# A change to a kernel

A Trainium2 kernel in Tile for eight cores. Each change is traced through the code before it is run; then its result is given, and at the end why.

## The inputs

From the reference program:

~~~python
D_MODEL = 1024
BATCH = 1
SEQ = 2048
DEPTH = 1
CTX_LEN = 256
GRID_W = 64
D_INNER = 2 * D_MODEL
W_POOL = D_INNER // 2
W_SSD = D_INNER - W_POOL
POOL_WINDOWS = (2, 4, 8, 16)
N_POOL_GROUPS = len(POOL_WINDOWS)
POOL_GROUP_W = W_POOL // N_POOL_GROUPS
SSD_HEADDIM = 64
SSD_HEADS = W_SSD // SSD_HEADDIM
SSD_GROUPS = 4
SSD_HEADS_PER_GROUP = SSD_HEADS // SSD_GROUPS
D_STATE = 128
D_CONV = 4
CONV_LEFT = D_CONV // 2
CHUNK = 128
N_DIR = 2
GN = SSD_GROUPS * D_STATE
CONV_DIM = W_SSD + 2 * GN
OFF_POOL_Z = W_POOL
OFF_SSD_Z = 2 * W_POOL
OFF_XBC = 2 * W_POOL + W_SSD
OFF_DT = OFF_XBC + CONV_DIM
PROJ_DIM = OFF_DT + N_DIR * SSD_HEADS
EPS = 1e-6
kernel_name = "hybrid_pool_ssd_prefix_dit_block"
_first_inputs = setup_float32
_narrow_inputs = setup_float32
~~~

The reference program's inputs, by name, type and shape, before any split over the cores:

~~~text
x: bfloat16 [1, 2048, 1024]
c: bfloat16 [1, 1024]
ctx: bfloat16 [1, 256, 1024]
c_ctx: bfloat16 [1024]
norm_w: bfloat16 [1, 1024]
w_ada: bfloat16 [1, 1024, 3072]
b_ada: bfloat16 [1, 3072]
w_in: bfloat16 [1, 1024, 5152]
conv_w: bfloat16 [1, 4, 2048]
conv_b: bfloat16 [1, 2048]
a_log: bfloat16 [1, 2, 16]
dt_bias: bfloat16 [1, 2, 16]
d_skip: bfloat16 [1, 16]
ssd_norm_w: bfloat16 [1, 1024]
pool_w: bfloat16 [1, 4, 256, 256]
pool_scale: bfloat16 [1, 1024]
w_out: bfloat16 [1, 2048, 1024]
final_norm_w: bfloat16 [1024]
~~~

## The kernel

This version passes the check below. Parts that the changes do not touch are left out, as marked.

~~~python
import ml_dtypes
import numpy as np
from concourse import bass, mybir
from concourse.libnrt import PhysicalAddress, get_dma_mask_from_physical, logical_to_physical_core_id
BF = mybir.dt.bfloat16
F32 = mybir.dt.float32
AF = mybir.ActivationFunctionType
OP = mybir.AluOpType
G8 = [list(range(8))]
ALL = ("core_a", "core_b", "hbm")
GRP = ("core_a", "core_b")
EPS = 1e-6
def input_shard_spec():
    return {
        "ctx": (None, ALL, None),
        "w_ada": (None, None, ALL),
        "b_ada": (None, ALL),
        "a_log": (None, None, GRP),
        "dt_bias": (None, None, GRP),
        "d_skip": (None, GRP),
        "pool_w": (None, GRP, None, "hbm"),
        "pool_scale": (None, ALL),
    }
def _tables():
    i = np.arange(128)
    ident = np.eye(128)
    uf = (i[:, None] <= i[None, :]).astype(np.float32)
    ub = (i[:, None] >= i[None, :]).astype(np.float32)
    cb = np.concatenate([ident, uf, ub], 1).astype(ml_dtypes.bfloat16)
    cf = np.concatenate([ident, uf, ub], 1).astype(np.float32)
    def box(n, w):
        m = np.zeros((n, n))
        for t in range(n):
            lo, hi = max(t - w // 2, 0), min(t + w - w // 2, n)
            m[lo:hi, t] = 1.0 / (hi - lo)
        return m
# ... lines 37 to 47 left out
def kernel(tc, ins, outs):
    nc = tc.nc
    out = outs[0]
    V, S, P, T = nc.vector, nc.scalar, nc.gpsimd, nc.tensor
    cb_np, cf_np, pool_np, hm_np = _tables()
    cb_d = nc.inline_tensor(cb_np, name="cb_table")
    cf_d = nc.inline_tensor(cf_np, name="cf_table")
    pool_d = nc.inline_tensor(pool_np, name="pool_table")
    half_d = nc.inline_tensor(hm_np, name="half_table")
    pid = nc.partition_id()
# ... lines 58 to 63 left out
    with contextlib.ExitStack() as es:
        big = es.enter_context(tc.tile_pool(name="big", bufs=1))
        sb = es.enter_context(tc.tile_pool(name="sb", bufs=1))
        dr = es.enter_context(tc.tile_pool(name="dr", bufs=1, space=bass.MemoryType.DRAM))
        ps = es.enter_context(tc.tile_pool(name="ps", bufs=1, space=bass.MemoryType.PSUM))
        def mm_ps(name="mm"):
            return ps.tile([128, 512], F32, name=name, tag="mm", bufs=4)
        def tr_ps(name="tr", dt=BF, n=1024):
            return ps.tile([128, n], dt, name=name, tag="tr", bufs=2)
        def sm_ps(name="sm"):
            return ps.tile([128, 512], F32, name=name, tag="sm", bufs=2)
        xc = big.tile([32, 1024], BF, name="xc", offset=130144)
        nc.sync.dma_start(out=xc[:], in_=ins["ctx"][0])
        rows1 = big.tile([27, 128], BF, name="rows1", offset=147552)
        S.dma_start(out=rows1[0:8, :], in_=ins["c"][0].rearrange("(k p) -> k p", p=128))
        S.dma_start(out=rows1[8:16, :], in_=ins["c_ctx"][:].rearrange("(k p) -> k p", p=128))
        S.dma_start(out=rows1[16:24, :], in_=ins["norm_w"][0].rearrange("(k p) -> k p", p=128))
        S.dma_start(out=rows1[24:27, :], in_=ins["b_ada"][0].rearrange("(k p) -> k p", p=128))
        cb = sb.tile([128, 384], BF, name="cb")
        nc.sync.dma_start(out=cb[:], in_=cb_d[:])
        xi = [big.tile([128, 1024], BF, name=f"xi{q}", offset=52800 + 2048 * q) for q in range(2)]
        for q in range(2):
            nc.sync.dma_start(out=xi[q][:], in_=x_in[0, bass.ds(pid * 128 + q * 1024, 128), :])
        wada = big.tile([128, 8, 384], BF, name="wada", offset=124000)
        nc.sync.dma_start(out=wada[:], in_=ins["w_ada"][0].rearrange("(k p) c -> p k c", p=128))
        warm = sb.tile([1, 8], F32, name="warm")
        V.memset(warm[:], 0.0)
        S.activation(warm[:], warm[:], AF.Silu)
        ident = cb[:, 0:128]
        cf = big.tile([128, 384], F32, name="cf", offset=144480)
        wu = big.tile([128, 8, 256], BF, name="wu", offset=115808)
        wraw = big.tile([128, 8, 904], BF, name="wraw", offset=66560)
        dtb_in = sb.tile([1, 8], BF, name="dtb_in")
        nc.sync.dma_start(out=dtb_in[:], in_=ins["dt_bias"][:].rearrange("a d h -> a (d h)"))
        al_in = sb.tile([128, 8], BF, name="al_in")
        nc.sync.dma_start(out=al_in[:], in_=ins["a_log"][:].rearrange("a d h -> (a d h)").partition_broadcast(128))
        dsk_in = sb.tile([128, 4], BF, name="dsk_in")
        nc.sync.dma_start(out=dsk_in[:], in_=ins["d_skip"][0].partition_broadcast(128))
        hmask = sb.tile([128, 2], F32, name="hmask")
        nc.sync.dma_start(out=hmask[:], in_=half_d[bass.ds(half * 128, 128), :])
        nc.sync.dma_start(out=cf[:], in_=cf_d[:])
        w_k = w_in[0].rearrange("(k p) c -> p k c", p=128)
        wdt32 = big.tile([128, 8, 32], BF, name="wdt32", offset=147040)
# ... lines 107 to 110 left out
        rows2 = big.tile([21, 128], BF, name="rows2", offset=147808)
# ... lines 112 to 116 left out
        P.dma_start(out=rows2[8:12, :], in_=cw[:, bass.ds(g * 128 + 1024, 128)])
        P.dma_start(out=rows2[12:16, :], in_=cw[:, bass.ds(g * 128 + 1536, 128)])
# ... lines 119 to 127 left out
        P.dma_start(out=rows2[20:21, :], in_=ins["pool_scale"][:])
        nwr = sb.tile([128, 256], BF, name="nwr")
        P.dma_start(
            out=nwr[:], in_=ins["ssd_norm_w"][0, bass.ds(g * 256, 256)].partition_broadcast(128)
        )
        cbr = sb.tile([128, 256], BF, name="cbr")
        V.memset(cbr[:], 0.0)
        P.dma_start(out=cbr[0:1, :], in_=cbias[bass.ds(g * 256, 256)].rearrange("(j p) -> j p", j=1))
        nc.sync.dma_start(out=wraw[:, :, 648:776], in_=w_k[:, :, bass.ds(g * 128 + 4608, 128)])
        wlin = big.tile([128, 2, 128], BF, name="wlin", offset=146528)
        ptab = sb.tile([128, 384], BF, name="ptab")
        ones_f = big.tile([128, 128], F32, name="ones_f", offset=146016)
        P.memset(ones_f[:], 1.0)
        ones_b = sb.tile([128, 128], BF, name="ones_b")
        P.memset(ones_b[:], 1.0)
        t1 = tr_ps("t1")
        T.transpose(t1[:, 0:27], rows1[:], ident[0:27, 0:27])
        cols1 = sb.tile([128, 27], F32, name="cols1")
        V.tensor_copy(cols1[:], t1[:, 0:27])
        silc = sb.tile([128, 2, 8], BF, name="silc")
# ... lines 148 to 158 left out
        modo = sb.tile([128, 3, 2], F32, name="modo")
# ... lines 160 to 165 left out
        hms = big.tile([128, 9, 8, 132], BF, name="hms", offset=148576)
        hcT = big.tile([128, 8, 32], BF, name="hcT", offset=65088)
        junk = [big.tile([128, 1024], BF, name=f"junk{q}", offset=o) for q, o in ((0, 63040), (1, 140384))]
        xn = [big.tile([128, 1024], BF, name=f"xn{q}", offset=56896 + 2048 * q) for q in range(3)]
        ss = [sb.tile([128, 1], F32, name=f"ss{q}") for q in range(3)]
        rs = [sb.tile([128, 1], F32, name=f"rs{q}") for q in range(3)]
        def rsqrt(dst, x, n=2):
            np_, w = x.shape[0], x.shape[1]
            uid[0] += 1
            hx = sb.tile([128, w], F32, name=f"rq_h{uid[0]}", tag=f"rq_h{w}", bufs=2)
            y = sb.tile([128, w], F32, name=f"rq_y{uid[0]}", tag=f"rq_y{w}", bufs=2)
            t = sb.tile([128, w], F32, name=f"rq_t{uid[0]}", tag=f"rq_t{w}", bufs=2)
# ... lines 178 to 181 left out
            for i in range(n):
# ... lines 183 to 187 left out
                V.scalar_tensor_tensor(dst if i == n - 1 else y, t, 1.5, y, OP.add, OP.mult)
        def norm_rows(src, dst, np_, j):
            if j == 0:
                V.scalar_tensor_tensor(
                    junk[1][0:np_, :], src, 1.0 / 1024.0, src, OP.mult, OP.mult, accum_out=ss[j][0:np_, :]
                )
            else:
                S.activation(junk[0][0:np_, :], src, AF.Square, scale=1.0 / 32.0, accum_out=ss[j][0:np_, :])
            V.tensor_scalar(ss[j][0:np_, :], ss[j][0:np_, :], EPS, None, OP.add)
            rsqrt(rs[j][0:np_, :], ss[j][0:np_, :])
            V.tensor_scalar(dst, src, rs[j][0:np_, :], None, OP.mult)
# ... lines 199 to 224 left out
        modv = sb.tile([128, 24, 2], F32, name="modv")
        hmA = big.tile([128, 8, 8, 132], BF, name="hmA", offset=0)
        hmB = big.tile([128, 8, 8, 132], BF, name="hmB", offset=16896)
        hmc = big.tile([128, 8, 8, 32], BF, name="hmc", offset=132192)
        with tc.collective(
            replica_groups=G8, shared_outs=[modv[:], hmA[:], hmc[:]], sems=3, stream="in"
        ) as cc:
# ... lines 232 to 248 left out
            )
            cc.wait_inc(cc.sems[0], i0, acquire=[modv[:]])
            cc.wait_inc(cc.sems[1], i1, acquire=[hmc[:]])
            cc.wait_inc(cc.sems[2], i2, acquire=[hmA[:]])
        sh_b = sb.tile([128, 8, 2], BF, name="sh_b")
        V.tensor_copy(sh_b[:], modv[:, 0:8, :])
        A = sb.tile([128, 2, 8], F32, name="A")
        for c_ in range(2):
            V.scalar_tensor_tensor(A[:, c_, :], modv[:, 8:16, c_], 1.0, cols1[:, 16:24], OP.add, OP.mult)
        V.tensor_copy(
            wraw[:, :, 0:8].rearrange("p k (d h) -> p k d h", d=2),
            wdt32[:].rearrange("p k (d h) -> p k d h", d=2)[:, :, :, bass.ds(g * 4, 4)],
        )
        wctx = big.tile([128, 8, 384], BF, name="wctx", offset=81024)
        wdtc = big.tile([128, 8, 8], BF, name="wdtc", offset=148064)
        wlat = big.tile([128, 8, 904], BF, name="wlat", offset=101344)
        V.tensor_tensor(
            wdtc[:], wraw[:, :, 0:8], A[:, 1, :].unsqueeze(2).broadcast_to([128, 8, 8]), OP.mult
        )
        for k in range(8):
            S.activation(wctx[:, k, :], wraw[:, k, 264:648], AF.Copy, scale=A[:, 1, k : k + 1])
        S.dma_start(out=wu[:], in_=w_k[:, :, bass.ds(g * 256, 256)])
        S.dma_start(out=wlin[:], in_=ins["pool_w"][0, 0].rearrange("(k p) c -> p k c", p=128))
        S.dma_start(out=wraw[:, :, 776:904], in_=w_k[:, :, bass.ds(pid * 128 + 1024, 128)])
        S.dma_start(out=ptab[:], in_=pool_d[bass.ds(g * 128, 128), :])
        wo = big.tile([128, 16, 1024], BF, name="wo", offset=33792)
        wo_d = ins["w_out"][0].rearrange("(k p) c -> p k c", p=128)
        for j in range(8):
            S.dma_start(out=wo[:, j * 2 : j * 2 + 2, :], in_=wo_d[:, j * 2 : j * 2 + 2, :])
        hmn = big.tile([128, 8, 256], BF, name="hmn", offset=136288)
        V.tensor_copy(hmn[:].rearrange("p k (r t) -> p r k t", r=8), hmc[:])
        for k in range(8):
            V.tensor_scalar(wlat[:, k, 0:264], wraw[:, k, 0:264], A[:, 0, k : k + 1], None, OP.mult)
        for k in range(8):
            V.tensor_scalar(wlat[:, k, 264:776], wraw[:, k, 264:776], A[:, 0, k : k + 1], None, OP.mult)
        bcol_ps = sm_ps("bcol_ps")
        ccols = [264, 392, 520, 648, 776]
        for j, c0 in enumerate(ccols):
            for k in range(8):
                T.matmul(
                    bcol_ps[:, j * 2 : j * 2 + 2],
                    wraw[:, k, c0 : c0 + 128],
                    sh_b[:, k, :],
                    start=(k == 0),
                    stop=(k == 7),
                )
        bcol = sb.tile([128, 5, 2], F32, name="bcol")
        V.tensor_copy(bcol[:], bcol_ps[:, 0:10])
        brow_ps = sm_ps("brow_ps")
        for c0, n, c_, o0 in ((0, 8, 0, 0), (0, 8, 1, 8), (8, 256, 0, 16)):
            for k in range(8):
                T.matmul(
                    brow_ps[0:1, o0 : o0 + n],
                    sh_b[:, k, c_ : c_ + 1],
                    wraw[:, k, c0 : c0 + n],
                    start=(k == 0),
                    stop=(k == 7),
                )
        brow_zs = sb.tile([128, 264], BF, name="brow_zs")
        V.memset(brow_zs[:], 0.0)
        V.tensor_copy(brow_zs[0:1, 8:264], brow_ps[0:1, 16:272])
        dtrow = sb.tile([1, 2, 8], F32, name="dtrow")
        V.tensor_tensor(
            dtrow[:],
            brow_ps[0:1, 0:16].rearrange("p (c m) -> p c m", c=2),
            dtb_in[:].unsqueeze(1).broadcast_to([1, 2, 8]),
            OP.add,
        )
        dtb_ps = sm_ps("dtb_ps")
        T.matmul(dtb_ps[:, 0:16], ones_f[0:1, :], dtrow[:].rearrange("p c m -> p (c m)"), start=True, stop=True)
        dtb = sb.tile([128, 2, 8], F32, name="dtb")
        V.tensor_copy(dtb[:], dtb_ps[:, 0:16])
        hal = sb.tile([128, 8, 4], BF, name="hal")
        P.tensor_copy(hal[:, :, 0:2], hmA[:, 7, :, 128:130])
        P.tensor_copy(hal[:, :, 2:3], hmA[:, 0, :, 130:131])
        t2 = tr_ps("t2")
        T.transpose(t2[:, 0:21], rows2[:], ident[0:21, 0:21])
        cols2 = sb.tile([128, 21], F32, name="cols2")
        V.tensor_copy(cols2[:], t2[:, 0:21])
        diag = big.tile([128, 16, 128], BF, name="diag", offset=97248)
        dcol = [[k * 2 for k in range(4)], [k * 2 + 1 for k in range(4)], [8, 9, 10, 11], [12, 13, 14, 15]]
        for ti in range(4):
            for k in range(4):
                j = dcol[ti][k]
                V.tensor_scalar(diag[:, ti * 4 + k, :], ident, cols2[:, j : j + 1], None, OP.mult)
        cbcol = [cols2[:, 16 + ti : 17 + ti] for ti in range(4)]
        diagd = sb.tile([128, 4, 128], BF, name="diagd")
        dsk = sb.tile([128, 4], F32, name="dsk")
        V.tensor_copy(dsk[:], dsk_in[:])
        for h in range(4):
            V.tensor_scalar(diagd[:, h, :], ident, dsk[:, h : h + 1], None, OP.mult)
        a8 = sb.tile([128, 8], F32, name="a8")
        grow = sb.tile([128, 1024], BF, name="grow")
        for kk in range(2):
            gp = mm_ps("gp")
            for k in range(4):
                dg = big.tile([128, 128], BF, name=f"dg{kk}{k}", offset=142432 + 256 * (k % 2))
                V.tensor_scalar(dg[:], ident, modv[:, 16 + kk * 4 + k, 0:1], None, OP.mult)
                T.matmul(gp[:, k * 128 : k * 128 + 128], ones_b[:], dg[:], start=True, stop=True)
            S.copy(grow[:, kk * 512 : kk * 512 + 512], gp[:])
        uT = [big.tile([128, 1027], BF, name=f"uT{t}", offset=87296 + 2080 * t) for t in range(4)]
        uTc = [big.tile([128, 259], BF, name=f"uTc{t}", offset=95616 + 544 * t) for t in range(3)]
        for t in range(3):
            P.memset(uTc[t][:, 0:2], 0.0)
            P.memset(uTc[t][:, 258:259], 0.0)
            pc = mm_ps("pc")
            for k in range(8):
                T.matmul(
                    pc[:, 0:256],
                    wctx[:, k, t * 128 : t * 128 + 128],
                    hmn[:, k, :],
                    start=(k == 0),
                    stop=(k == 7),
                )
            V.tensor_scalar(uTc[t][:, 2:258], pc[:, 0:256], bcol[:, t, 1:2], None, OP.add)
        dtv = sb.tile([128, 10, 8], F32, name="dtv")
        zs = sb.tile([128, 8, 256], BF, name="zs")
        for i in range(10):
            pz = mm_ps("pz")
            for k in range(8):
                if i < 2:
                    T.matmul(
                        pz[:, 0:8], hmn[:, k, i * 128 : i * 128 + 128], wdtc[:, k, :], start=(k == 0), stop=(k == 7)
                    )
                else:
                    T.matmul(
                        pz[:, 0:264], hmA[:, i - 2, k, 0:128], wlat[:, k, 0:264], start=(k == 0), stop=False
                    )
            if i >= 2:
                T.matmul(pz[:, 0:264], ones_b[:], brow_zs[:], start=False, stop=True)
            V.tensor_tensor(dtv[:, i, :], pz[:, 0:8], dtb[:, 1 if i < 2 else 0, :], OP.add)
            if i >= 2:
                S.activation(zs[:, i - 2, :], pz[:, 8:264], AF.Silu)
        dta = sb.tile([128, 10, 8], F32, name="dta")
        e_ = sb.tile([128, 10, 8], F32, name="e_")
        lg = sb.tile([128, 10, 8], F32, name="lg")
        po = sb.tile([128, 10, 8], F32, name="po")
        mk = sb.tile([128, 10, 8], mybir.dt.uint32, name="mk")
        dt = sb.tile([128, 10, 8], F32, name="dt")
        adt = sb.tile([128, 10, 8], F32, name="adt")
# ... lines 389 to 406 left out
        ac = sb.tile([128, 20, 8], F32, name="ac")
        V.tensor_copy(ac[:], ac_ps[:, 0:160])
        tot = ac[:, 10:20, :]
        dcy = sb.tile([128, 10, 8], F32, name="dcy")
        S.activation(dcy[:], tot, AF.Exp)
        tmp = sb.tile([128, 10, 8], F32, name="tmp")
        wst = sb.tile([128, 10, 8], F32, name="wst")
# ... lines 414 to 417 left out
        tots = sb.tile([128, 8, 8], F32, name="tots")
        V.tensor_copy(tots[:, :, 0:4], tot[:, 9:1:-1, 0:4])
        V.tensor_copy(tots[:, :, 4:8], tot[:, 2:10, 4:8])
        aft = sb.tile([128, 9, 8], F32, name="aft")
# ... lines 422 to 425 left out
        wend = sb.tile([128, 8, 8], F32, name="wend")
        V.tensor_tensor(wend[:, :, 0:4], aft[:, 7::-1, 0:4], wst[:, 2:10, 0:4], OP.mult)
        V.tensor_tensor(wend[:, :, 4:8], aft[:, 0:8, 4:8], wst[:, 2:10, 4:8], OP.mult)
        lnd = sb.tile([128, 8, 8], F32, name="lnd")
        acl = sb.tile([128, 8, 8], F32, name="acl")
        V.tensor_scalar(lnd[:], dt[:, 2:10, :], 1e-38, None, OP.max)
        S.activation(lnd[:], lnd[:], AF.Ln)
        V.tensor_tensor(acl[:], ac[:, 2:10, :], lnd[:], OP.subtract)
        acT_ps = ps.tile([128, 512], F32, name="acT_ps", tag="sm", bufs=2)
        T.transpose(acT_ps[0:64, 0:128], ac[:, 2:10, :].rearrange("p c m -> p (c m)"), cf[:, 0:128])
        acT = sb.tile([64, 128], F32, name="acT")
        V.tensor_copy(acT[:], acT_ps[0:64, 0:128])
        eaT = big.tile([64, 128], BF, name="eaT", offset=148192)
        S.activation(eaT[:], acT[:], AF.Exp)
        ea_d = dr.tile([64, 128], BF, name="ea_d")
        nc.sync.dma_start(out=ea_d[:], in_=eaT[:])
        ac_d = dr.tile([64, 128], F32, name="ac_d")
        nc.sync.dma_start(out=ac_d[:], in_=acT[:])
        for j in range(16):
            V.tensor_tensor(wo[:, j, :], wo[:, j, :], grow[:], OP.mult)
        P.tensor_copy(hms[:, 8, 0, 131:132], wo[:, 15, 0:1])
        with tc.collective(replica_groups=G8, shared_outs=[hmB[:]], sems=1, stream="in2") as cc:
            i3 = cc.remote_dma_broadcast_einops(
                hmB[:].rearrange("p r k t -> p r (k t)"),
# ... lines 450 to 490 left out
        SC = [big.tile([128, 2, 8, 128], BF, name=f"SC{i}", offset=sc_o[i]) for i in range(8)]
        ar_o = [132192, 136288, 140384, 144480, 148576, 87296, 91392, 132192]
        segs = {}
        def decay(i):
            AR = big.tile([128, 8, 128], F32, name=f"AR{i}", offset=ar_o[i])
            nc.sync.dma_start(
                out=AR[:].rearrange("p m l -> p (m l)"),
                in_=ac_d[i * 8 : i * 8 + 8, :].rearrange("m l -> (m l)").partition_broadcast(128),
            )
            nc.sync.dma_start(
                out=SC[i][:, 1].rearrange("p m l -> p (m l)"),
                in_=ea_d[i * 8 : i * 8 + 8, :].rearrange("m l -> (m l)").partition_broadcast(128),
            )
            for m in range(8):
                V.tensor_scalar(
                    AR[:, m, :], AR[:, m, :], acl[:, i, m : m + 1], lnd[:, i, m : m + 1], OP.subtract, OP.min
                )
            segs[i] = AR
        def decay_exp(i):
            S.activation(SC[i][:, 0], segs[i][:], AF.Exp, bias=zc[:])
        for i in range(5):
            decay(i)
        BT = sb.tile([128, 10, 128], BF, name="BT")
        CT = sb.tile([128, 8, 128], BF, name="CT")
        xt = sb.tile([128, 10, 256], BF, name="xt")
        Bt = sb.tile([128, 10, 128], BF, name="Bt")
        def conv_ch(t, src, o, n, dst):
            pv = mm_ps("pv")
            for k in range(4):
                T.matmul(pv[:, 0:n], diag[:, t * 4 + k, :], src[:, o + k : o + k + n], start=(k == 0), stop=(k == 3))
            S.activation(dst, pv[:, 0:n], AF.Silu, bias=cbcol[t])
        def conv_tok(src, o, i):
            pv = mm_ps("pvt")
            for t in range(2):
# ... lines 525 to 548 left out
        for j in range(2):
# ... lines 550 to 552 left out
            V.tensor_copy(Bt[:, j * 5 : j * 5 + 5, :], tb[:, 0:640])
        def weigh(eng, dst, i, w):
            eng.tensor_tensor(
                dst.rearrange("p (d h c) -> p d h c", d=2, h=4),
                xt[:, i, :].rearrange("p (h c) -> p h c", h=4).unsqueeze(1).broadcast_to([128, 2, 4, 64]),
                w.rearrange("p (d h) -> p d h", d=2).unsqueeze(3).broadcast_to([128, 2, 4, 64]),
                OP.mult,
            )
        xw = [
            big.tile([128, 512], BF, name=f"xw{i}", offset=(119904 + 1024 * i if i < 2 else 152672 + 1024 * (i - 2)))
            for i in range(10)
        ]
        for i in range(10):
            weigh(P if i >= 2 else V, xw[i][:], i, wst[:, i, :])
        hctx = sb.tile([128, 512], F32, name="hctx")
        def bcast8(ap):
            return ap.unsqueeze(2).broadcast_to([128, 8, 64])
        def v8(ap):
            return ap.rearrange("p (m c) -> p m c", m=8)
        with tc.high_priority():
            for s_ in range(2):
# ... lines 574 to 578 left out
                else:
                    dcx = sb.tile([128, 8], F32, name="dcx")
# ... lines 581 to 584 left out
            wsel = sb.tile([128, 8, 4], F32, name="wsel")
            asel = sb.tile([128, 4], F32, name="asel")
# ... lines 587 to 589 left out
            for i in range(8):
                xe = big.tile([128, 256], BF, name=f"xe{i}", offset=162912 + 512 * (i % 2))
# ... lines 592 to 598 left out
            htmp = sb.tile([128, 256], F32, name="htmp")
            esel = sb.tile([128, 256], BF, name="esel")
# ... lines 601 to 607 left out
            ercv = big.tile([128, 8, 256], BF, name="ercv", offset=119904)
# ... lines 609 to 613 left out
        for k in range(8):
            V.tensor_scalar(wlat[:, k, 776:904], wraw[:, k, 776:904], A[:, 0, k : k + 1], None, OP.mult)
        zp = sb.tile([128, 2048], BF, name="zp")
        def nat(a, n):
            return half * (2 * n) + n * a if a < 2 else (1 - half) * (2 * n) + n * (a - 2)
        for a in range(4):
            src = hmA if a < 2 else hmB
            pz = mm_ps("pzp")
            for k in range(8):
                T.matmul(
                    pz[:],
                    wlat[:, k, 776:904],
                    src[:, 4 * (a % 2) : 4 * (a % 2) + 4, k, 0:128],
                    start=(k == 0),
# ... lines 628 to 630 left out
        wuT = big.tile([128, 2, 1024], BF, name="wuT", offset=119904)
# ... lines 632 to 638 left out
        wul = big.tile([128, 8, 128], BF, name="wul", offset=160864)
        for kk in range(2):
# ... lines 641 to 656 left out
        vA = big.tile([128, 16, 128], BF, name="vA", offset=115808)
        for b in range(4):
            src, r0 = (hmA if b < 2 else hmB), (b % 2) * 4
            pv = mm_ps("pva")
            for j in range(4):
                for k in range(8):
# ... lines 663 to 668 left out
                    )
            S.copy(vA[:, b * 4 : b * 4 + 4, :], pv[:])
        zc = sb.tile([128, 1], F32, name="zc")
        V.tensor_scalar(zc[:], zp[:, bass.ds(nat(3, 512), 1)], 0.0, 0.0, OP.min, OP.max)
        for i in range(5):
            decay_exp(i)
# ... lines 675 to 677 left out
        def masked(i):
            gps = sm_ps("gps")
            T.matmul(gps[:, 0:128], BT[:, 2 + i, :], CT[:, i, :], start=True, stop=True)
            Gm = big.tile([128, 2, 128], BF, name=f"Gm{i}", offset=163936 + 512 * (i % 2))
            V.tensor_tensor(
                Gm[:],
                gps[:, 0:128].unsqueeze(1).broadcast_to([128, 2, 128]),
                cb[:, 128:384].rearrange("p (d l) -> p d l", d=2),
                OP.mult,
            )
            sv = SC[i][:, 0].rearrange("p (d h) l -> p d h l", d=2)
            V.tensor_tensor(sv, sv, Gm[:].unsqueeze(2).broadcast_to([128, 2, 4, 128]), OP.mult)
            (P if i >= 4 else V).tensor_tensor(
                SC[i][:, 1], SC[i][:, 1], CT[:, i : i + 1, :].broadcast_to([128, 8, 128]), OP.mult
            )
        dcp = sb.tile([128, 8, 8], F32, name="dcp")
        V.tensor_copy(dcp[:, :, 0:4], dcy[:, 2:10, 0:4])
        V.tensor_copy(dcp[:, :, 4:8], dcy[:, 9:1:-1, 4:8])
        hb = big.tile([128, 8, 512], BF, name="hb", offset=144480)
        with tc.high_priority():
            hcur = sb.tile([128, 512], F32, name="hcur0", tag="hcur", bufs=2)
            V.tensor_copy(hcur[:], hctx[:])
            oth = g * 2 + 1 - half
            V.tensor_copy(
                hcur[:].rearrange("p (d c) -> p d c", d=2)[:, bass.ds(1 - half, 1), :],
                ercv[:, bass.ds(oth, 1), :],
            )
            for s_ in range(8):
                P.tensor_copy(hb[:, s_, 0:256], hcur[:, 0:256])
                P.tensor_copy(hb[:, 7 - s_, 256:512], hcur[:, 256:512])
                if s_ == 7:
                    break
                pst = sm_ps("pst")
                T.matmul(pst[:, 0:256], Bt[:, 2 + s_, :], xw[2 + s_][:, 0:256], start=True, stop=True)
                T.matmul(pst[:, 256:512], Bt[:, 9 - s_, :], xw[9 - s_][:, 256:512], start=True, stop=True)
                hnew = sb.tile([128, 512], F32, name=f"hcur{s_ + 1}", tag="hcur", bufs=2)
                V.tensor_tensor(v8(hnew[:]), v8(hcur[:]), bcast8(dcp[:, s_, :]), OP.mult)
                V.tensor_tensor(hnew[:], hnew[:], pst[:], OP.add)
                hcur = hnew
        for i in range(8):
            masked(i)
        rb = big.tile([128, 64, 32], BF, name="rb", offset=0)
        nv = big.tile([128, 64, 32], BF, name="nv", offset=4096)
        tB = big.tile([128, 16, 128], BF, name="tB", offset=8192)
        psnd = big.tile([128, 2, 8, 128], BF, name="psnd", offset=16896)
        prcv = big.tile([128, 2, 8, 128], BF, name="prcv", offset=20992)
        def pool_branch():
            for b in range(4):
                for half_, dst in ((0, rb), (1, nv)):
# ... lines 727 to 782 left out
        xo = [big.tile([128, 1024], BF, name=f"xo{q}", offset=25088 + 2048 * q) for q in range(2)]
# ... lines 784 to 789 left out
        fw = big.tile([128, 1024], BF, name="fw", offset=29184)
        nc.sync.dma_start(out=fw[:], in_=ins["final_norm_w"][:].partition_broadcast(128))
        def ssd_round(q, snd):
            gts = []
            gs = sb.tile([128, 2, 4], F32, name="gs", tag="gs", bufs=2)
            for j in range(4):
                i = q * 4 + j
                py = sm_ps("py")
# ... lines 798 to 807 left out
                gt = big.tile([128, 256], BF, name=f"gt{i}", offset=31232 + 512 * j)
                V.tensor_tensor(gt[:], py[:, 0:256], zs[:, i, :], OP.mult)
                jg = big.tile([128, 256], BF, name=f"jg{i}", offset=33280)
# ... lines 811 to 814 left out
            for j in range(4):
# ... lines 816 to 823 left out
                )
        def out_pool(q):
            po_ = [mm_ps("po") for _ in range(2)]
            for n in range(2):
                T.matmul(po_[n][:], ident, xo[q][:, n * 512 : n * 512 + 512], start=True, stop=False)
                for r in range(8):
                    T.matmul(po_[n][:], prcv[:, q, r, :], wo[:, r, n * 512 : n * 512 + 512], start=False, stop=False)
            return po_
        def finish(q, rcv, po_):
            jk = big.tile([128, 1024], BF, name=f"jk{q}", offset=140384)
            ot = big.tile([128, 1024], BF, name=f"ot{q}", offset=(142432, 138336)[q])
# ... lines 835 to 845 left out
            fs = sb.tile([128, 2], F32, name=f"fs{q}")
            fr = sb.tile([128, 2], F32, name=f"fr{q}")
# ... lines 848 to 862 left out
            og = big.tile([128, 8, 1024], BF, name=f"og{q}", offset=(66560, 144480)[q])
# ... lines 864 to 893 left out
        for q in range(2):
            snd = big.tile([128, 2, 8, 64], BF, name=f"snd{q}", offset=12288 + 2048 * q)
            rcv = big.tile([128, 2, 8, 64], BF, name=f"rcv{q}", offset=160864 + 2048 * q)
# ... lines 897 to 906 left out
~~~

## The check

Each version is built for the chip and then run in the instruction-level simulator with its race detector on. The run must end, and the outputs must be finite and agree with the reference within bounds. A version can fail by a data race, a semaphore race, a deadlock, NaN or inf, wrong values, a read of memory that it has not written, or a refusal by the build. The simulator fills memory that was never written with NaN and refuses most reads of bytes that still belong to an earlier tile. Tile gives a tile its slot at its first write; tiles of one tag take their slots in the order in which the code first writes them, while other ready work may be reordered; a deadlock over slots is found when the kernel is built. The race detector takes semaphore waits and drains, with what follows from them, as order. Queue order serves between TensorE's matmuls and transposes, except in the row-tile case below; on another engine it does not order a compute instruction's write after an earlier compute instruction's read, whatever the distance. It also counts as data races, when nothing orders them, two engines on one PSUM bank and 32-partition quadrant, reads included; two matmuls from different row tiles of one tiling mode into one bank and quadrant; and two Pool instructions in which different Q7 cores both read or both write the same 16 partitions, the cores being counted from each operand's start partition. A wait on an engine's compute instruction covers its earlier compute instructions. Most reads of SBUF or PSUM bytes last written under another tensor's name are refused, padding included.

## Change 1, to the kernel above

~~~diff
--- before.py
+++ after.py
@@ -74,13 +74,13 @@
             return ps.tile([128, 512], F32, name=name, tag="sm", bufs=2)
         xc = big.tile([32, 1024], BF, name="xc", offset=130144)
         nc.sync.dma_start(out=xc[:], in_=ins["ctx"][0])
+        cb = sb.tile([128, 384], BF, name="cb")
+        S.dma_start(out=cb[:], in_=cb_d[:])
         rows1 = big.tile([27, 128], BF, name="rows1", offset=147552)
         S.dma_start(out=rows1[0:8, :], in_=ins["c"][0].rearrange("(k p) -> k p", p=128))
         S.dma_start(out=rows1[8:16, :], in_=ins["c_ctx"][:].rearrange("(k p) -> k p", p=128))
         S.dma_start(out=rows1[16:24, :], in_=ins["norm_w"][0].rearrange("(k p) -> k p", p=128))
         S.dma_start(out=rows1[24:27, :], in_=ins["b_ada"][0].rearrange("(k p) -> k p", p=128))
-        cb = sb.tile([128, 384], BF, name="cb")
-        nc.sync.dma_start(out=cb[:], in_=cb_d[:])
         xi = [big.tile([128, 1024], BF, name=f"xi{q}", offset=52800 + 2048 * q) for q in range(2)]
         for q in range(2):
             nc.sync.dma_start(out=xi[q][:], in_=x_in[0, bass.ds(pid * 128 + q * 1024, 128), :])
@@ -134,7 +134,7 @@
         V.memset(cbr[:], 0.0)
         P.dma_start(out=cbr[0:1, :], in_=cbias[bass.ds(g * 256, 256)].rearrange("(j p) -> j p", j=1))
         nc.sync.dma_start(out=wraw[:, :, 648:776], in_=w_k[:, :, bass.ds(g * 128 + 4608, 128)])
-        wlin = big.tile([128, 2, 128], BF, name="wlin", offset=146528)
+        wlin = sb.tile([128, 2, 128], BF, name="wlin")
         ptab = sb.tile([128, 384], BF, name="ptab")
         ones_f = big.tile([128, 128], F32, name="ones_f", offset=146016)
         P.memset(ones_f[:], 1.0)
@@ -250,74 +250,127 @@
             cc.wait_inc(cc.sems[0], i0, acquire=[modv[:]])
             cc.wait_inc(cc.sems[1], i1, acquire=[hmc[:]])
             cc.wait_inc(cc.sems[2], i2, acquire=[hmA[:]])
-        sh_b = sb.tile([128, 8, 2], BF, name="sh_b")
-        V.tensor_copy(sh_b[:], modv[:, 0:8, :])
-        A = sb.tile([128, 2, 8], F32, name="A")
-        for c_ in range(2):
-            V.scalar_tensor_tensor(A[:, c_, :], modv[:, 8:16, c_], 1.0, cols1[:, 16:24], OP.add, OP.mult)
-        V.tensor_copy(
-            wraw[:, :, 0:8].rearrange("p k (d h) -> p k d h", d=2),
-            wdt32[:].rearrange("p k (d h) -> p k d h", d=2)[:, :, :, bass.ds(g * 4, 4)],
-        )
-        wctx = big.tile([128, 8, 384], BF, name="wctx", offset=81024)
-        wdtc = big.tile([128, 8, 8], BF, name="wdtc", offset=148064)
-        wlat = big.tile([128, 8, 904], BF, name="wlat", offset=101344)
-        V.tensor_tensor(
-            wdtc[:], wraw[:, :, 0:8], A[:, 1, :].unsqueeze(2).broadcast_to([128, 8, 8]), OP.mult
-        )
-        for k in range(8):
-            S.activation(wctx[:, k, :], wraw[:, k, 264:648], AF.Copy, scale=A[:, 1, k : k + 1])
-        S.dma_start(out=wu[:], in_=w_k[:, :, bass.ds(g * 256, 256)])
-        S.dma_start(out=wlin[:], in_=ins["pool_w"][0, 0].rearrange("(k p) c -> p k c", p=128))
-        S.dma_start(out=wraw[:, :, 776:904], in_=w_k[:, :, bass.ds(pid * 128 + 1024, 128)])
-        S.dma_start(out=ptab[:], in_=pool_d[bass.ds(g * 128, 128), :])
+        P.tensor_copy(wu[:, 0, 0:1], hms[:, 8, 0, 130:131])
+        nc.sync.dma_start(out=wu[:], in_=w_k[:, :, bass.ds(g * 256, 256)])
+        nc.sync.dma_start(out=wlin[:], in_=ins["pool_w"][0, 0].rearrange("(k p) c -> p k c", p=128))
+        nc.sync.dma_start(out=wraw[:, :, 776:904], in_=w_k[:, :, bass.ds(pid * 128 + 1024, 128)])
+        nc.sync.dma_start(out=ptab[:], in_=pool_d[bass.ds(g * 128, 128), :])
         wo = big.tile([128, 16, 1024], BF, name="wo", offset=33792)
         wo_d = ins["w_out"][0].rearrange("(k p) c -> p k c", p=128)
         for j in range(8):
-            S.dma_start(out=wo[:, j * 2 : j * 2 + 2, :], in_=wo_d[:, j * 2 : j * 2 + 2, :])
-        hmn = big.tile([128, 8, 256], BF, name="hmn", offset=136288)
-        V.tensor_copy(hmn[:].rearrange("p k (r t) -> p r k t", r=8), hmc[:])
-        for k in range(8):
-            V.tensor_scalar(wlat[:, k, 0:264], wraw[:, k, 0:264], A[:, 0, k : k + 1], None, OP.mult)
-        for k in range(8):
-            V.tensor_scalar(wlat[:, k, 264:776], wraw[:, k, 264:776], A[:, 0, k : k + 1], None, OP.mult)
-        bcol_ps = sm_ps("bcol_ps")
-        ccols = [264, 392, 520, 648, 776]
-        for j, c0 in enumerate(ccols):
+            nc.sync.dma_start(out=wo[:, j * 2 : j * 2 + 2, :], in_=wo_d[:, j * 2 : j * 2 + 2, :])
+        with tc.manual_schedule(engines={mybir.EngineType.DVE, mybir.EngineType.PE}):
+            sh_b = sb.tile([128, 8, 2], BF, name="sh_b")
+            V.tensor_copy(sh_b[:], modv[:, 0:8, :])
+            A = sb.tile([128, 2, 8], F32, name="A")
+            for c_ in range(2):
+                V.scalar_tensor_tensor(A[:, c_, :], modv[:, 8:16, c_], 1.0, cols1[:, 16:24], OP.add, OP.mult)
+            wctx = big.tile([128, 8, 384], BF, name="wctx", offset=81024)
+            wdtc = big.tile([128, 8, 8], BF, name="wdtc", offset=148064)
+            wlat = big.tile([128, 8, 904], BF, name="wlat", offset=101344)
             for k in range(8):
-                T.matmul(
-                    bcol_ps[:, j * 2 : j * 2 + 2],
-                    wraw[:, k, c0 : c0 + 128],
-                    sh_b[:, k, :],
-                    start=(k == 0),
-                    stop=(k == 7),
-                )
-        bcol = sb.tile([128, 5, 2], F32, name="bcol")
-        V.tensor_copy(bcol[:], bcol_ps[:, 0:10])
-        brow_ps = sm_ps("brow_ps")
-        for c0, n, c_, o0 in ((0, 8, 0, 0), (0, 8, 1, 8), (8, 256, 0, 16)):
+                S.activation(wctx[:, k, 0:256], wraw[:, k, 264:520], AF.Copy, scale=A[:, 1, k : k + 1])
+            hmn = big.tile([128, 8, 256], BF, name="hmn", offset=136288)
+            V.tensor_copy(hmn[:].rearrange("p k (r t) -> p r k t", r=8), hmc[:])
             for k in range(8):
-                T.matmul(
-                    brow_ps[0:1, o0 : o0 + n],
-                    sh_b[:, k, c_ : c_ + 1],
-                    wraw[:, k, c0 : c0 + n],
-                    start=(k == 0),
-                    stop=(k == 7),
-                )
-        brow_zs = sb.tile([128, 264], BF, name="brow_zs")
-        V.memset(brow_zs[:], 0.0)
-        V.tensor_copy(brow_zs[0:1, 8:264], brow_ps[0:1, 16:272])
-        dtrow = sb.tile([1, 2, 8], F32, name="dtrow")
-        V.tensor_tensor(
-            dtrow[:],
-            brow_ps[0:1, 0:16].rearrange("p (c m) -> p c m", c=2),
-            dtb_in[:].unsqueeze(1).broadcast_to([1, 2, 8]),
-            OP.add,
-        )
-        dtb_ps = sm_ps("dtb_ps")
-        T.matmul(dtb_ps[:, 0:16], ones_f[0:1, :], dtrow[:].rearrange("p c m -> p (c m)"), start=True, stop=True)
-        dtb = sb.tile([128, 2, 8], F32, name="dtb")
-        V.tensor_copy(dtb[:], dtb_ps[:, 0:16])
+                V.tensor_scalar(wctx[:, k, 256:384], wraw[:, k, 520:648], A[:, 1, k : k + 1], None, OP.mult)
+            V.tensor_copy(
+                wraw[:, :, 0:8].rearrange("p k (d h) -> p k d h", d=2),
+                wdt32[:].rearrange("p k (d h) -> p k d h", d=2)[:, :, :, bass.ds(g * 4, 4)],
+            )
+            V.tensor_tensor(
+                wdtc[:], wraw[:, :, 0:8], A[:, 1, :].unsqueeze(2).broadcast_to([128, 8, 8]), OP.mult
+            )
+            for k in range(8):
+                V.tensor_scalar(wlat[:, k, 0:264], wraw[:, k, 0:264], A[:, 0, k : k + 1], None, OP.mult)
+            bcol_ps = sm_ps("bcol_ps")
+            ccols = [264, 392, 520, 648, 776]
+            for j, c0 in enumerate(ccols[0:3]):
+                for k in range(8):
+                    T.matmul(
+                        bcol_ps[:, j * 2 : j * 2 + 2],
+                        wraw[:, k, c0 : c0 + 128],
+                        sh_b[:, k, :],
+                        start=(k == 0),
+                        stop=(k == 7),
+                    )
+            bcol = sb.tile([128, 5, 2], F32, name="bcol")
+            V.tensor_copy(bcol[:, 0:3, :], bcol_ps[:, 0:6])
+            def bias_col(j):
+                bp = sm_ps("bp")
+                for k in range(8):
+                    T.matmul(
+                        bp[:, 0:2], wraw[:, k, ccols[j] : ccols[j] + 128], sh_b[:, k, :], start=(k == 0), stop=(k == 7)
+                    )
+                V.tensor_copy(bcol[:, j, :], bp[:, 0:2])
+            uT = [big.tile([128, 1027], BF, name=f"uT{t}", offset=87296 + 2080 * t) for t in range(4)]
+            uTc = [big.tile([128, 259], BF, name=f"uTc{t}", offset=95616 + 544 * t) for t in range(3)]
+            for t in range(3):
+                P.memset(uTc[t][:, 0:2], 0.0)
+                P.memset(uTc[t][:, 258:259], 0.0)
+                pc = mm_ps("pc")
+                for k in range(8):
+                    T.matmul(
+                        pc[:, 0:256],
+                        wctx[:, k, t * 128 : t * 128 + 128],
+                        hmn[:, k, :],
+                        start=(k == 0),
+                        stop=(k == 7),
+                    )
+                V.tensor_scalar(uTc[t][:, 2:258], pc[:, 0:256], bcol[:, t, 1:2], None, OP.add)
+            brow_ps = sm_ps("brow_ps")
+            for c0, n, c_, o0 in ((0, 8, 0, 0), (0, 8, 1, 8), (8, 256, 0, 16)):
+                for k in range(8):
+                    T.matmul(
+                        brow_ps[0:1, o0 : o0 + n],
+                        sh_b[:, k, c_ : c_ + 1],
+                        wraw[:, k, c0 : c0 + n],
+                        start=(k == 0),
+                        stop=(k == 7),
+                    )
+            brow_zs = big.tile([128, 264], BF, name="brow_zs", offset=142944)
+            V.memset(brow_zs[:], 0.0)
+            V.tensor_copy(brow_zs[0:1, 8:264], brow_ps[0:1, 16:272])
+            dtrow = sb.tile([1, 2, 8], F32, name="dtrow")
+            V.tensor_tensor(
+                dtrow[:],
+                brow_ps[0:1, 0:16].rearrange("p (c m) -> p c m", c=2),
+                dtb_in[:].unsqueeze(1).broadcast_to([1, 2, 8]),
+                OP.add,
+            )
+            dtb_ps = sm_ps("dtb_ps")
+            T.matmul(dtb_ps[:, 0:16], ones_f[0:1, :], dtrow[:].rearrange("p c m -> p (c m)"), start=True, stop=True)
+            dtb = sb.tile([128, 2, 8], F32, name="dtb")
+            V.tensor_copy(dtb[:], dtb_ps[:, 0:16])
+            for k in range(8):
+                V.tensor_scalar(wlat[:, k, 264:776], wraw[:, k, 264:776], A[:, 0, k : k + 1], None, OP.mult)
+            bias_col(3)
+            dtv = sb.tile([128, 10, 8], F32, name="dtv")
+            zs = sb.tile([128, 8, 256], BF, name="zs")
+            for i in range(10):
+                pz = mm_ps("pz")
+                for k in range(8):
+                    if i < 2:
+                        T.matmul(
+                            pz[:, 0:8], hmn[:, k, i * 128 : i * 128 + 128], wdtc[:, k, :], start=(k == 0), stop=(k == 7)
+                        )
+                    else:
+                        T.matmul(
+                            pz[:, 0:264], hmA[:, i - 2, k, 0:128], wlat[:, k, 0:264], start=(k == 0), stop=False
+                        )
+                if i >= 2:
+                    T.matmul(pz[:, 0:264], ones_b[:], brow_zs[:], start=False, stop=True)
+                V.tensor_tensor(dtv[:, i, :], pz[:, 0:8], dtb[:, 1 if i < 2 else 0, :], OP.add)
+                if i >= 2:
+                    S.activation(zs[:, i - 2, :], pz[:, 8:264], AF.Silu)
+            grow = sb.tile([128, 1024], BF, name="grow")
+            for kk in range(2):
+                gp = mm_ps("gp")
+                for k in range(4):
+                    dg = big.tile([128, 128], BF, name=f"dg{kk}{k}", offset=142432 + 256 * (k % 2))
+                    V.tensor_scalar(dg[:], ident, modv[:, 16 + kk * 4 + k, 0:1], None, OP.mult)
+                    T.matmul(gp[:, k * 128 : k * 128 + 128], ones_b[:], dg[:], start=True, stop=True)
+                S.copy(grow[:, kk * 512 : kk * 512 + 512], gp[:])
         hal = sb.tile([128, 8, 4], BF, name="hal")
         P.tensor_copy(hal[:, :, 0:2], hmA[:, 7, :, 128:130])
         P.tensor_copy(hal[:, :, 2:3], hmA[:, 0, :, 130:131])
@@ -335,50 +388,11 @@
         diagd = sb.tile([128, 4, 128], BF, name="diagd")
         dsk = sb.tile([128, 4], F32, name="dsk")
         V.tensor_copy(dsk[:], dsk_in[:])
+        mneg = sb.tile([128, 256], BF, name="mneg")
+        V.tensor_scalar(mneg[:], cb[:, 128:384], 1e30, -1e30, OP.mult, OP.add)
         for h in range(4):
             V.tensor_scalar(diagd[:, h, :], ident, dsk[:, h : h + 1], None, OP.mult)
         a8 = sb.tile([128, 8], F32, name="a8")
-        grow = sb.tile([128, 1024], BF, name="grow")
-        for kk in range(2):
-            gp = mm_ps("gp")
-            for k in range(4):
-                dg = big.tile([128, 128], BF, name=f"dg{kk}{k}", offset=142432 + 256 * (k % 2))
-                V.tensor_scalar(dg[:], ident, modv[:, 16 + kk * 4 + k, 0:1], None, OP.mult)
-                T.matmul(gp[:, k * 128 : k * 128 + 128], ones_b[:], dg[:], start=True, stop=True)
-            S.copy(grow[:, kk * 512 : kk * 512 + 512], gp[:])
-        uT = [big.tile([128, 1027], BF, name=f"uT{t}", offset=87296 + 2080 * t) for t in range(4)]
-        uTc = [big.tile([128, 259], BF, name=f"uTc{t}", offset=95616 + 544 * t) for t in range(3)]
-        for t in range(3):
-            P.memset(uTc[t][:, 0:2], 0.0)
-            P.memset(uTc[t][:, 258:259], 0.0)
-            pc = mm_ps("pc")
-            for k in range(8):
-                T.matmul(
-                    pc[:, 0:256],
-                    wctx[:, k, t * 128 : t * 128 + 128],
-                    hmn[:, k, :],
-                    start=(k == 0),
-                    stop=(k == 7),
-                )
-            V.tensor_scalar(uTc[t][:, 2:258], pc[:, 0:256], bcol[:, t, 1:2], None, OP.add)
-        dtv = sb.tile([128, 10, 8], F32, name="dtv")
-        zs = sb.tile([128, 8, 256], BF, name="zs")
-        for i in range(10):
-            pz = mm_ps("pz")
-            for k in range(8):
-                if i < 2:
-                    T.matmul(
-                        pz[:, 0:8], hmn[:, k, i * 128 : i * 128 + 128], wdtc[:, k, :], start=(k == 0), stop=(k == 7)
-                    )
-                else:
-                    T.matmul(
-                        pz[:, 0:264], hmA[:, i - 2, k, 0:128], wlat[:, k, 0:264], start=(k == 0), stop=False
-                    )
-            if i >= 2:
-                T.matmul(pz[:, 0:264], ones_b[:], brow_zs[:], start=False, stop=True)
-            V.tensor_tensor(dtv[:, i, :], pz[:, 0:8], dtb[:, 1 if i < 2 else 0, :], OP.add)
-            if i >= 2:
-                S.activation(zs[:, i - 2, :], pz[:, 8:264], AF.Silu)
         dta = sb.tile([128, 10, 8], F32, name="dta")
         e_ = sb.tile([128, 10, 8], F32, name="e_")
         lg = sb.tile([128, 10, 8], F32, name="lg")
@@ -430,7 +444,7 @@
         acl = sb.tile([128, 8, 8], F32, name="acl")
         V.tensor_scalar(lnd[:], dt[:, 2:10, :], 1e-38, None, OP.max)
         S.activation(lnd[:], lnd[:], AF.Ln)
-        V.tensor_tensor(acl[:], ac[:, 2:10, :], lnd[:], OP.subtract)
+        V.tensor_tensor(acl[:], lnd[:], ac[:, 2:10, :], OP.subtract)
         acT_ps = ps.tile([128, 512], F32, name="acT_ps", tag="sm", bufs=2)
         T.transpose(acT_ps[0:64, 0:128], ac[:, 2:10, :].rearrange("p c m -> p (c m)"), cf[:, 0:128])
         acT = sb.tile([64, 128], F32, name="acT")
@@ -441,8 +455,8 @@
         nc.sync.dma_start(out=ea_d[:], in_=eaT[:])
         ac_d = dr.tile([64, 128], F32, name="ac_d")
         nc.sync.dma_start(out=ac_d[:], in_=acT[:])
-        for j in range(16):
-            V.tensor_tensor(wo[:, j, :], wo[:, j, :], grow[:], OP.mult)
+        for j in range(8):
+            P.tensor_tensor(wo[:, j, :], wo[:, j, :], grow[:], OP.mult)
         P.tensor_copy(hms[:, 8, 0, 131:132], wo[:, 15, 0:1])
         with tc.collective(replica_groups=G8, shared_outs=[hmB[:]], sems=1, stream="in2") as cc:
             i3 = cc.remote_dma_broadcast_einops(
@@ -501,13 +515,17 @@
                 out=SC[i][:, 1].rearrange("p m l -> p (m l)"),
                 in_=ea_d[i * 8 : i * 8 + 8, :].rearrange("m l -> (m l)").partition_broadcast(128),
             )
-            for m in range(8):
-                V.tensor_scalar(
-                    AR[:, m, :], AR[:, m, :], acl[:, i, m : m + 1], lnd[:, i, m : m + 1], OP.subtract, OP.min
-                )
+            av = AR[:].rearrange("p (d h) l -> p d h l", d=2)
+            V.tensor_tensor(
+                av,
+                av,
+                mneg[:].rearrange("p (d l) -> p d l", d=2).unsqueeze(2).broadcast_to([128, 2, 4, 128]),
+                OP.add,
+            )
             segs[i] = AR
         def decay_exp(i):
-            S.activation(SC[i][:, 0], segs[i][:], AF.Exp, bias=zc[:])
+            for m in range(8):
+                S.activation(SC[i][:, 0, m, :], segs[i][:, m, :], AF.Exp, bias=nacl[:, i, m : m + 1])
         for i in range(5):
             decay(i)
         BT = sb.tile([128, 10, 128], BF, name="BT")
@@ -563,7 +581,7 @@
             for i in range(10)
         ]
         for i in range(10):
-            weigh(P if i >= 2 else V, xw[i][:], i, wst[:, i, :])
+            weigh(V, xw[i][:], i, wst[:, i, :])
         hctx = sb.tile([128, 512], F32, name="hctx")
         def bcast8(ap):
             return ap.unsqueeze(2).broadcast_to([128, 8, 64])
@@ -616,6 +634,7 @@
         zp = sb.tile([128, 2048], BF, name="zp")
         def nat(a, n):
             return half * (2 * n) + n * a if a < 2 else (1 - half) * (2 * n) + n * (a - 2)
+        bias_col(4)
         for a in range(4):
             src = hmA if a < 2 else hmB
             pz = mm_ps("pzp")
@@ -670,25 +689,22 @@
             S.copy(vA[:, b * 4 : b * 4 + 4, :], pv[:])
         zc = sb.tile([128, 1], F32, name="zc")
         V.tensor_scalar(zc[:], zp[:, bass.ds(nat(3, 512), 1)], 0.0, 0.0, OP.min, OP.max)
+        nacl = sb.tile([128, 8, 8], F32, name="nacl")
+        V.tensor_scalar(nacl[:], acl[:], zc[:], None, OP.add)
         for i in range(5):
             decay_exp(i)
         for i in range(5, 8):
             decay(i)
             decay_exp(i)
+        def carry(i):
+            P.tensor_tensor(SC[i][:, 1], SC[i][:, 1], CT[:, i : i + 1, :].broadcast_to([128, 8, 128]), OP.mult)
         def masked(i):
             gps = sm_ps("gps")
             T.matmul(gps[:, 0:128], BT[:, 2 + i, :], CT[:, i, :], start=True, stop=True)
-            Gm = big.tile([128, 2, 128], BF, name=f"Gm{i}", offset=163936 + 512 * (i % 2))
+            Gm = big.tile([128, 128], BF, name=f"Gm{i}", offset=163936 + 256 * (i % 4))
+            S.copy(Gm[:], gps[:, 0:128])
             V.tensor_tensor(
-                Gm[:],
-                gps[:, 0:128].unsqueeze(1).broadcast_to([128, 2, 128]),
-                cb[:, 128:384].rearrange("p (d l) -> p d l", d=2),
-                OP.mult,
-            )
-            sv = SC[i][:, 0].rearrange("p (d h) l -> p d h l", d=2)
-            V.tensor_tensor(sv, sv, Gm[:].unsqueeze(2).broadcast_to([128, 2, 4, 128]), OP.mult)
-            (P if i >= 4 else V).tensor_tensor(
-                SC[i][:, 1], SC[i][:, 1], CT[:, i : i + 1, :].broadcast_to([128, 8, 128]), OP.mult
+                SC[i][:, 0], SC[i][:, 0], Gm[:].unsqueeze(1).broadcast_to([128, 8, 128]), OP.mult
             )
         dcp = sb.tile([128, 8, 8], F32, name="dcp")
         V.tensor_copy(dcp[:, :, 0:4], dcy[:, 2:10, 0:4])
@@ -703,8 +719,8 @@
                 ercv[:, bass.ds(oth, 1), :],
             )
             for s_ in range(8):
-                P.tensor_copy(hb[:, s_, 0:256], hcur[:, 0:256])
-                P.tensor_copy(hb[:, 7 - s_, 256:512], hcur[:, 256:512])
+                S.copy(hb[:, s_, 0:256], hcur[:, 0:256])
+                S.copy(hb[:, 7 - s_, 256:512], hcur[:, 256:512])
                 if s_ == 7:
                     break
                 pst = sm_ps("pst")
@@ -714,6 +730,10 @@
                 V.tensor_tensor(v8(hnew[:]), v8(hcur[:]), bcast8(dcp[:, s_, :]), OP.mult)
                 V.tensor_tensor(hnew[:], hnew[:], pst[:], OP.add)
                 hcur = hnew
+        for i in range(8):
+            carry(i)
+        for j in range(8, 16):
+            P.tensor_tensor(wo[:, j, :], wo[:, j, :], grow[:], OP.mult)
         for i in range(8):
             masked(i)
         rb = big.tile([128, 64, 32], BF, name="rb", offset=0)
~~~

### Trace

1. Hunks in diff order.
   - `cb` load moves to the ACT queue, ahead of `rows1`.
   - `wlin` goes from `big` at 146528 to pool `sb`.
   - One `P.tensor_copy` writes `wu[:, 0, 0:1]` from `hms[:, 8, 0, 130:131]`. The loads of `wu`, `wlin`, `wraw[776:904]`, `ptab` and `wo` move to SP and come earlier.
   - A `tc.manual_schedule` region fixes DVE and PE order. In it `wctx` is split between ACT and DVE, and `bcol` between a 3-column copy and `bias_col(3)`, with `bias_col(4)` called later, before the `zp` loop. `brow_zs` goes to `big` at 142944. The `pc`, `pz` and `gp` loops are reordered (tags `mm`, `sm`).
   - New `mneg`; sign of `acl` flipped; `wo` scaling moves to Pool in two halves.
   - `decay` adds `mneg`; `decay_exp` makes eight Exp calls with bias `nacl`.
   - `weigh` all on DVE; `carry` on Pool; `Gm` halves in size and is copied by ACT; `hb` copies on ACT.

2. Does the new Pool copy read an unwritten `hms` element? Lines 199 to 224, which fill `hms`, are left out. The halo use is `hmA[:, 7, :, 128:130]` and `hmA[:, 0, :, 130:131]`. The second broadcast's destination is `hmB[:].rearrange("p r k t -> p r (k t)")`, a full 8*132 row, and the passing code writes slot 8's spare column 131 just before it. That suggests slot 8 is its source, in which case column 130 must be defined already. Its argument lines are unseen, so this is support, not proof. The later DMA overwrites all of `wu`, so the copied value is irrelevant.

3. Can the moved SP loads block themselves? `wu` waits on the Pool copy, which waits on producers of `hms`, all earlier in the code. `wo` at 33792..66560 covers `xi` (52800), `xn` (56896), `junk0` (63040) and `hcT` (65088). Their readers come before these loads in the code, and `hmB` ends at 16896+16896 = 33792. Later SP loads (`ea_d`, AR) only queue behind, and none of the earlier producers needs them. No cycle.

4. Byte ranges of `brow_zs`: 142944 + 264*2 = 143472. `dg` is 142432 + 512 = 142944, adjacent. `cf` starts at 144480. `junk1` is 140384..142432. The next owner is AR2, 140384..144480, whose DMA follows the last `pz` matmul in code. The rows are defined: `V.memset(brow_zs[:], 0.0)` comes first, then row 0 columns 8:264.

5. Space in `sb`: added `wlin` 512, `mneg` 512, `nacl` 256; removed `brow_zs` 528. Growth is 752 bytes before padding. The printed `big` extent is 148576 + 9*8*132*2 = 167584, leaving about 45,200 of about 212,800. The printed `sb` tiles of the old kernel come to roughly 42000, with omitted small ones and padding beyond that. The total cannot be formed exactly; the growth likely fits.

6. PSUM slots in the region. Tag `sm`, bufs 2: `bcol_ps` slot 0, `brow_ps` slot 1. `dtb_ps` takes slot 0 after `V.tensor_copy(bcol[:, 0:3, :], bcol_ps[:, 0:6])`. `bp` takes slot 1 after `dtrow` is read from `brow_ps`. Both releasing DVE instructions precede the waiting matmuls in code, and neither needs a later PE instruction. Tag `mm`, bufs 4: three `pc`, ten `pz`, two `gp`. The fifth allocation, `pz` i=1, needs `pc` 0 released by the `uTc` write. A middle one, `pz` i=5, needs `pz` 1 read by `dtv`. The last `gp` needs `pz` 8 read by `dtv` and Silu. The `dg` writes wait for the matmul two before. The fixed orders agree, so there is no deadlock.

7. Data in the region. `bcol_ps` j=0..2 reads `wraw` 264..648; `brow_ps` reads 0..264 after DVE fills 0:8. `wctx` columns 0:256 come from `wraw` 264:520 on ACT and 256:384 from 520:648 on DVE; together 384 columns, as before. `bcol` column 3 is filled by `bias_col(3)` and column 4 by `bias_col(4)`, which reads `wraw[776:904]` just before the `zp` loop. Is `wraw` still alive there? The unchanged `V.tensor_scalar(wlat[:, k, 776:904], wraw[:, k, 776:904], ...)` stands directly above, so nothing may have taken those bytes earlier.

8. The decay arithmetic. Before: exp(min(ac_l - (ac_s - ln dt), ln dt)), then mask. After: `mneg` = cb*1e30 - 1e30, which is 0 where cb is 1 and -1e30 where cb is 0; the Trainium skill says VectorE computes in fp32, so 1e30 cancels exactly. Bias is `acl` = ln dt - ac_s, so kept entries give the same exponent. On the kept triangle the difference of cumulative sums is not positive for a decaying state, so the lost `min` matters only at rounding. Dropped entries become exp(-1e30) = 0, finite. Axes: partition s, free l; cb 128:256 serves the first four heads and 256:384 the rest, matching the old `Gm` layout. Printed users of `acl` are `nacl` alone.

9. `nacl` is written before the first `decay_exp(0)` call, from `zc`, which is min then max with 0, hence 0. Bias `nacl[:, i, m : m + 1]` is a [128,1] fp32 SBUF operand, a form the Trainium skill allows ACTIVATE. AR0 and AR7 share 132192; AR7 is loaded after the Exps of AR0.

10. `masked`: `Gm` is 256 bytes at 163936 + 256*(i%4), so i=0 at 163936, i=3 ending at 164960, i=4 reusing the first. The slot is freed by the DVE product of i-4. `gps` in PSUM is read by ACT, legal. The DVE product is unmasked, but `SC[i][:, 0]` is already masked. The Pool products in `carry` touch SBUF only and all start at partition 0, so each Q7 core keeps its own partitions.

11. `hb` on ACT at 144480..152672 overlaps AR3 and AR4. Those are read by `decay_exp(3)` and `decay_exp(4)` on ACT, earlier in code. Could high priority put the copy in front and hang? The slot is not free until those Exps are placed, so the copy is not ready. `hcur` with two buffers: `hcur2` needs both copies of `hcur0`, and these depend on nothing later.

12. `wo` halves: j=0..7 scaled early, j=8..15 after `carry`, each once. `out_pool` reads r<8; the unseen round must use the others later. `P.tensor_copy(hms[:, 8, 0, 131:132], wo[:, 15, 0:1])` now reads the loaded, unscaled weight into a spare column. The later scaling of j=15 is a write after that read, on one tile, which the framework tracks.

13. Weighing: no fault was met on the printed lines. The riskiest new access is the read of `hms[:, 8, 0, 130:131]`, supported by the full-row broadcast of `(k t)` rather than closed. Next are the `sb` space and the eight-way Exp rewrite, whose algebra holds. The forecast is a pass.

Verdict before the run: it passes the check (chance of passing: 77 in 100).

### Result

The version passed the check.

## Why change 1 passed

A near version produced NaN or inf:

~~~text
concourse.bass_interp.WorkerFailure: Worker process crashed during simulation: 2 (exit code 1), 3 (exit code 1), 5 (exit code 1)
Worker 2 raised bass_rust.NonfiniteError: dt.float32@AR0_861_set+256:[[1024, 128], [1, 128]]_acted has 3871 nonfinite elements, 23.626708984375%
(The other workers' errors are in this exception's `raised`, and on stderr.)
~~~

From that version to this one:

~~~diff
--- before.py
+++ after.py
@@ -329,5 +329,5 @@
                         stop=(k == 7),
                     )
-            brow_zs = sb.tile([128, 264], BF, name="brow_zs")
+            brow_zs = big.tile([128, 264], BF, name="brow_zs", offset=142944)
             V.memset(brow_zs[:], 0.0)
             V.tensor_copy(brow_zs[0:1, 8:264], brow_ps[0:1, 16:272])
@@ -389,4 +389,6 @@
         dsk = sb.tile([128, 4], F32, name="dsk")
         V.tensor_copy(dsk[:], dsk_in[:])
+        mneg = sb.tile([128, 256], BF, name="mneg")
+        V.tensor_scalar(mneg[:], cb[:, 128:384], 1e30, -1e30, OP.mult, OP.add)
         for h in range(4):
             V.tensor_scalar(diagd[:, h, :], ident, dsk[:, h : h + 1], None, OP.mult)
@@ -514,4 +516,11 @@
                 in_=ea_d[i * 8 : i * 8 + 8, :].rearrange("m l -> (m l)").partition_broadcast(128),
             )
+            av = AR[:].rearrange("p (d h) l -> p d h l", d=2)
+            V.tensor_tensor(
+                av,
+                av,
+                mneg[:].rearrange("p (d l) -> p d l", d=2).unsqueeze(2).broadcast_to([128, 2, 4, 128]),
+                OP.add,
+            )
             segs[i] = AR
         def decay_exp(i):
@@ -693,16 +702,9 @@
             gps = sm_ps("gps")
             T.matmul(gps[:, 0:128], BT[:, 2 + i, :], CT[:, i, :], start=True, stop=True)
-            Gm = big.tile([128, 2, 128], BF, name=f"Gm{i}", offset=163936 + 512 * (i % 2))
+            Gm = big.tile([128, 128], BF, name=f"Gm{i}", offset=163936 + 256 * (i % 4))
+            S.copy(Gm[:], gps[:, 0:128])
             V.tensor_tensor(
-                Gm[:],
-                gps[:, 0:128].unsqueeze(1).broadcast_to([128, 2, 128]),
-                cb[:, 128:384].rearrange("p (d l) -> p d l", d=2),
-                OP.mult,
-            )
-            sv = SC[i][:, 0].rearrange("p (d h) l -> p d h l", d=2)
-            for d in range(2):
-                V.scalar_tensor_tensor(
-                    sv[:, d], sv[:, d], 3e38, Gm[:, d : d + 1, :].broadcast_to([128, 4, 128]), OP.min, OP.mult
-                )
+                SC[i][:, 0], SC[i][:, 0], Gm[:].unsqueeze(1).broadcast_to([128, 8, 128]), OP.mult
+            )
         dcp = sb.tile([128, 8, 8], F32, name="dcp")
         V.tensor_copy(dcp[:, :, 0:4], dcy[:, 2:10, 0:4])
~~~

The riskiest place is the decay exponent. The kernel before the change clamped it with `OP.subtract, OP.min` against `lnd`, so entries on the dropped triangle, where the difference of cumulative sums turns positive, could not overflow. This change deletes the clamp and feeds AR straight to eight `AF.Exp` calls with `bias=nacl[:, i, m : m + 1]`. What keeps it finite is the new `V.tensor_tensor` in `decay`. It adds `mneg`, which `V.tensor_scalar(mneg[:], cb[:, 128:384], 1e30, -1e30, OP.mult, OP.add)` makes 0 on kept entries and -1e30 on dropped ones. Dropped entries therefore give exp of about -1e30, which is 0; kept ones still give exp(ac_l - ac_s + ln dt).

The near version lacked that add. It let Exp overflow and only afterwards applied `3e38` with `OP.min` and the mask in `masked`. Its message names the activation result of `AR0`, `..._acted has 3871 nonfinite elements`. The rule, from the message, is that the simulator rejects a nonfinite activation result at the instruction itself, so a clamp one instruction later comes too late. The count is 23.6% of 16384 elements, the size of one head's slice `AR[:, m, :]`, and fits part of one triangle.

On a chip. No chip run of this version is shown, and a pass in the simulator leaves that open.

The trace in hindsight. The forecast was right. Step 8 decided it: kept entries have exponents that are "not positive" before ln dt, and "Dropped entries become exp(-1e30) = 0, finite". It did not say that without the add those entries would overflow at the Exp itself. Step 6 has one wrong index: the last `gp` is the fifteenth `mm` allocation, so with four buffers it waits for the eleventh, `pz` i=7, not `pz` 8; that read too comes earlier in the code, so its conclusion stands. Step 5's 752 bytes, before padding, recount correctly, but its old `sb` total was an estimate. Step 2 rested on the left-out `hms` fill and broadcast arguments, and step 12 on the left-out lines that use `wo` 8 to 15. The pass settles for this check the doubts over `hms[:, 8, 0, 130:131]`, the `sb` space and the two halves of `wo`.

To carry over. When a change removes a clamp before an Exp and masks instead, check that the masking reaches the exponent before the activation, since a min or mask on its result comes after the nonfinite value has been detected.
